# A change to a kernel

A Trainium2 kernel in raw Bass. Each change is traced through the code before it is run; then its result is given, and at the end why.

## The inputs

From the reference program:

~~~python
D_MODEL = 1024
BATCH = 1
SEQ = 256
DEPTH = 2
N_BRANCH = 4
BRANCH_WIDTH = 256
Q_BLOCK = 128
EPS = 1e-6
NEG_BIG = -1e30
DSA_HEADS = 4
DSA_HEAD_DIM = 64
DSA_Q_LATENT = 128
DSA_KV_LATENT = 128
IDX_HEADS = 8
IDX_DIM = 32
TOPK_MAX = 256
RWKV_HEADS = 4
RWKV_HEAD_DIM = 64
RWKV_LORA_W = 64
RWKV_LORA_A = 64
RWKV_LORA_G = 128
RWKV_GN_EPS = 64e-5
MLSTM_HEADS = 4
MLSTM_QK_DIM = 32
MLSTM_V_DIM = 64
MLSTM_CHUNK = 64
CONV_WIDTH = 4
GATE_SOFTCAP = 15.0
FOX_HEADS = 4
FOX_HEAD_DIM = 64
D_FF_DENSE = 2816
N_EXPERTS = 8
TOP_K_EXPERTS = 2
D_FF_EXPERT = 3584
N_DENSE_LAYERS = (DEPTH + 1) // 2
N_MOE_LAYERS = DEPTH // 2
DSA_SPLITS = (DSA_Q_LATENT, DSA_KV_LATENT, IDX_DIM, IDX_HEADS)
RWKV_WIDTH = RWKV_HEADS * RWKV_HEAD_DIM
RWKV_SPLITS = (RWKV_WIDTH, RWKV_WIDTH, RWKV_WIDTH, RWKV_LORA_W, RWKV_LORA_A, RWKV_LORA_G)
FOX_SPLITS = (FOX_HEADS * FOX_HEAD_DIM,) * 3 + (FOX_HEADS,)
GATE_SPLITS = (D_MODEL,) * N_BRANCH
D_IN = sum(GROUP_SPLITS)
~~~

The reference program's inputs, by name, type and shape:

~~~text
x: float32 [1, 256, 1024]
norm_mix_g: float32 [2, 1024]
w_in: float32 [2, 1024, 6964]
dsa_g_cq: float32 [2, 128]
dsa_g_ckv: float32 [2, 128]
dsa_g_kidx: float32 [2, 32]
dsa_w_uq: float32 [2, 128, 4, 128]
dsa_w_qidx: float32 [2, 128, 8, 32]
dsa_w_uv: float32 [2, 4, 128, 64]
rwkv_mu: float32 [2, 1024]
rwkv_w0: float32 [2, 256]
rwkv_w_up: float32 [2, 64, 256]
rwkv_a0: float32 [2, 256]
rwkv_a_up: float32 [2, 64, 256]
rwkv_g_up: float32 [2, 128, 256]
rwkv_k_k: float32 [2, 256]
rwkv_k_a: float32 [2, 256]
rwkv_r_k: float32 [2, 4, 64]
rwkv_ln_g: float32 [2, 256]
rwkv_ln_b: float32 [2, 256]
mlstm_conv_w: float32 [2, 4, 256]
mlstm_conv_b: float32 [2, 256]
mlstm_b_i: float32 [2, 4]
mlstm_b_f: float32 [2, 4]
mlstm_norm_g: float32 [2, 256]
fox_b_f: float32 [2, 4]
w_branch: float32 [2, 4, 256, 1024]
w_out: float32 [2, 1024, 1024]
norm_ffn_g: float32 [2, 1024]
ffn_w1: float32 [1, 1024, 2816]
ffn_w3: float32 [1, 1024, 2816]
ffn_w2: float32 [1, 2816, 1024]
moe_router: float32 [1, 1024, 8]
moe_w1: float32 [1, 8, 1024, 3584]
moe_w3: float32 [1, 8, 1024, 3584]
moe_w2: float32 [1, 8, 3584, 1024]
final_norm_g: float32 [1024]
~~~

## The kernel

This version passes the check below. Parts that the changes do not touch are left out, as marked.

~~~python
import numpy as np
# ... lines 2 to 7 stand in the diff
P = 128
D = 1024
T = 256
TT = T // P
KC = D // P
LAYERS = 2
FF_DENSE = 2816
FF_EXPERT = 3584
EXPERTS = 8
# ... lines 17 to 77 left out
        elif s in GROUPS or s.startswith("out"):
# ... lines 79 to 91 left out
RING = 6
PIECE = 2048
MIX_PIECES = sum(2 if (s in GROUPS or s.startswith("out")) else 1 if s.startswith("br") else 0 for s in SCHEDULE)
DENSE_BLOCKS = FF_DENSE // P
DENSE_GROUPS = -(-DENSE_BLOCKS // 4)
DENSE_PIECES = 4 * DENSE_GROUPS + DENSE_BLOCKS // 2
EXP_GROUPS = FF_EXPERT // 512
EXP_BLOCKS = FF_EXPERT // P
EXP_PIECES = 4 * EXP_GROUPS + EXP_BLOCKS // 2
FIRST_DENSE = MIX_PIECES
# ... lines 102 to 107 stand in the diff
        out[name] = (at, n)
        at += n
    return out, at
CONST, N_CONST = _columns([("ident", 128), ("pair_ones", 128), ("pair_mean", 128), ("negtri", 128), ("masks", 256),
                           ("level", 768), ("ident64", 64), ("reset", 256), ("ones", 256), ("before", 128),
                           ("iota", 256), ("pick", 8), ("eps", 1), ("gn_eps", 1), ("one", 1), ("is_f", 1), ("is_i", 1)])
SMALL, N_SMALL = _columns([("w_uq", 512), ("w_qidx", 256), ("w_uv", 256), ("wa_up", 256), ("g_up", 256), ("router", 64),
                           ("g_mix", 8), ("g_ffn", 8), ("mu", 8), ("w0", 2), ("a0", 2), ("k_k", 2), ("k_a", 2), ("r_k", 2),
                           ("ln_g", 2), ("ln_b", 2), ("conv_w", 8), ("conv_b", 2), ("gate_b", 1)])
ROW, N_ROW = _columns([("g_cq", 128), ("g_ckv", 128), ("g_kidx", 32), ("ml_g", 256)])
def constants():
    c = np.zeros((P, N_CONST), np.float32)
    i, j = np.arange(P)[:, None], np.arange(P)[None, :]
    def put(name, value):
        at, n = CONST[name]
# ... lines 123 to 145 left out
def build(nc, x_in, stream, small_in, row_in, const_in, final_in, out):
    sems = {}
    def sem(name):
        if name not in sems:
            sems[name] = nc.alloc_semaphore(name)
        return sems[name]
    def sb(name, shape):
        return nc.alloc_sbuf_tensor(name, shape, F32)
# ... lines 154 to 167 stand in the diff
        return const[:, at:at + n]
    def s_(l, name):
        at, n = SMALL[name]
        return small[l][:, at:at + n]
    def r_(l, name):
        at, n = ROW[name]
        return row[l][:, at:at + n]
    top = [0]
    def area(*shape):
        n = int(np.prod(shape))
        a = arena[:, top[0]:top[0] + n]
        top[0] += n
        assert top[0] <= ARENA, top[0]
        if len(shape) == 2:
            a = a.rearrange("p (a b) -> p a b", a=shape[0])
        if len(shape) == 3:
            a = a.rearrange("p (a b c) -> p a b c", a=shape[0], b=shape[1])
        if len(shape) == 4:
            a = a.rearrange("p (a b c d) -> p a b c d", a=shape[0], b=shape[1], c=shape[2])
        return a
# ... lines 188 to 218 left out
    top[0] = shared
# ... lines 220 to 235 left out
    Zm = area(8, T)
    bon = area(2, T)
    Ys, Yc, Yq = Wf, t0, cml
# ... lines 239 to 249 stand in the diff
    yexp = area(D)
    rank = area(TT, EXPERTS + 1)
    took = area(TT, EXPERTS + 1)
# ... lines 253 to 261 stand in the diff
        return pb[EP_BANK[name]][:, :].rearrange("p (a b) -> p a b", a=512 // n)
    def bank(name):
        return pb[EP_BANK[name]]
    def full(eng, l, name):
        b = EP_BANK[name]
        eng.wait_ge(sem(f"bank{b}_full"), l * len(EP_IN_BANK[b]) + EP_NO[name] + 1)
    def drained(eng, l, name):
        b = EP_BANK[name]
        eng.wait_ge(sem(f"bank{b}_free"), l * len(EP_IN_BANK[b]) + EP_NO[name] + 1)
    def freed(name):
        return sem(f"bank{EP_BANK[name]}_free")
    def begin(eng, l, name):
        b = EP_BANK[name]
        before = l * len(EP_IN_BANK[b]) + EP_NO[name]
# ... lines 276 to 279 left out
    HEADS = [(h, h // 2, slice(64 * (h % 2), 64 * (h % 2) + 64)) for h in range(4)]
    def tsl(tt):
        return slice(tt * P, tt * P + P)
    ctx_block = nc.Block()
# ... lines 284 to 307 stand in the diff
        sp.wait_ge(sem("out_ready"), 1)
        sp.dma_start(out.rearrange("b (t p) d -> p (b t) d", p=P), xn[:, :, :]).then_inc(sem("out_stored"), 16)
        sp.wait_ge(sem("out_stored"), 16)
    @block.tensor
    def _(pe):
        mm = nc.tensor.matmul
        pend = [0]
        ident = c_("ident")
        def smm(o, lhsT, rhs, start, stop):
            ins = mm(o, lhsT, rhs, start=start, stop=stop)
            if pend[0]:
                ins.then_inc(sem("piece_used"), pend[0])
                pend[0] = 0
            return ins
        def arrived(n):
            pe.wait_ge(sem(f"piece{n % RING}_in"), 16 * (n // RING + 1))
        def slot(n):
            return ring[:, n % RING, :].rearrange("p (k n) -> p k n", k=4)
        def slot2(n):
            return ring[:, n % RING, :].rearrange("p (k n) -> p k n", k=2)
        nxt = [0]
        def tm_group(outs, lhs, n0, at=0, width=512):
# ... lines 330 to 335 left out
                        ins.then_inc(sem("piece_used"), 1)
            return ins
        def fm_block(o, n0, at, width, last=False):
# ... lines 339 to 343 left out
                    ins.then_inc(sem("piece_used"), 1)
# ... lines 345 to 355 left out
        def z_group(l, step):
            n0 = nxt[0]
# ... lines 358 to 373 left out
                            ins.then_inc(sem("piece_used"), 1)
# ... lines 375 to 387 left out
                            ins.then_inc(sem("piece_used"), 1)
# ... lines 389 to 417 left out
        def out_group(l, half):
            n0 = nxt[0]
# ... lines 420 to 430 left out
                        ins.then_inc(sem("piece_used"), 1)
# ... lines 432 to 591 left out
        def rw_tr(l):
            def turn(ep, src):
# ... lines 594 to 657 left out
        def rw_state(l):
# ... lines 659 to 667 left out
            for c in range(2):
                cs = slice(64 * c, 64 * c + 64)
                begin(pe, l, f"rP{c}")
                for h, blk, ps in HEADS:
                    for tt in range(TT):
                        at = (blk * 2 + tt) * 64
# ... lines 674 to 676 left out
            for c in range(2):
                cs = slice(64 * c, 64 * c + 64)
                begin(pe, l, f"rG{c}")
                for h, blk, ps in HEADS:
                    for tt in range(TT):
                        at = (blk * 2 + tt) * 64
# ... lines 683 to 722 left out
        def mixer(l):
            nxt[0] = FIRST_MIX[l]
            for step in SCHEDULE:
# ... lines 726 to 782 left out
                elif step == "rw_state":
                    rw_state(l)
                elif step == "rw_Y":
# ... lines 786 to 824 stand in the diff
        dense()
        mixer(1)
        def route():
            drained(pe, 1, "norm_ffn1")
# ... lines 829 to 836 left out
            mm(pb[5][:, E1:2 * E1], c_("ones")[:, 0:P], took[:, 0, :], start=True, stop=False)
            mm(pb[5][:, E1:2 * E1], c_("before"), took[:, 1, :], start=False, stop=True)
            mm(pb[5][:, 2 * E1:3 * E1], c_("ones")[:, 0:P], took[:, 0, :], start=True, stop=False)
            mm(pb[5][:, 2 * E1:3 * E1], c_("ones")[:, 0:P], took[:, 1, :], start=False, stop=True).then_inc(sem("ranks"), 1)
        def gather(tag):
            for b in range(2):
# ... lines 843 to 874 stand in the diff
                    if g >= 1:
                        pe.wait_ge(sem(tag + "actT"), e * EXP_GROUPS + g)
                    for j in range(4):
                        ins = nc.tensor.transpose(pb[6][:, j * P:j * P + P], act[:, g % 2, j * P:j * P + P], ident)
                    ins.then_inc(sem(tag + "turned"), 1)
                def scatter(tt):
# ... lines 881 to 888 stand in the diff
                pe.wait_ge(sem(tag + "yexp"), e + 1)
                scatter(0)
                up(1)
                turn(0)
                scatter(1)
# ... lines 894 to 919 stand in the diff
                        pe.wait_ge(sem(tag + "added"), EXPERTS * 4 + half + 1)
                    mm(pb[4 + half][:, :], pickT[:, tsl(tt)], yexp[:, half * 512:half * 512 + 512], start=True, stop=True)\
                        .then_inc(sem(tag + "scattered"), 1)
        route()
        experts("main_", FIRST_EXPERT)
        pe.wait_ge(sem("over_known"), 1)
# ... lines 926 to 932 stand in the diff
        done = [0]
        def link(ins):
            done[0] += 1
            ins.then_inc(sem("act_chain"), 1)
            act_e.wait_ge(sem("act_chain"), done[0])
        def norm_stats(l, j):
# ... lines 939 to 943 left out
            a(stat[:, 2:4], stat[:, 0:2], ACT.Sqrt, bias=c_("eps"), scale=1.0 / D).then_inc(sem("norm_std"), 1)
        def evac_hT(l, step, gains):
            for b in range(2):
                full(act_e, l, f"{step}{b}")
                for kk in range(2):
                    k = 2 * b + kk
                    ins = a(hT[:, k, :], pb[b][:, kk * T:kk * T + T], ACT.Copy, scale=gains[:, k:k + 1] if gains is not None else 1.0)
                ins.then_inc(freed(f"{step}{b}"), 1)
# ... lines 952 to 962 left out
        def evac_probsT(l, eps):
            for i, ep in enumerate(eps):
                full(act_e, l, ep)
                a(probsT[:, 4 * i:4 * i + 4, :].rearrange("p a b -> p (a b)"), bank(ep)[:, :], ACT.Copy).then_inc(freed(ep), 1)
        def step_act(l, s):
            if s == "norm_mix":
                norm_stats(l, 2 * l)
# ... lines 970 to 976 stand in the diff
                full(act_e, l, s + "a")
                a(conv_in[:, :, 3:], bank2(s + "a"), ACT.Copy).then_inc(freed(s + "a"), 1)
            elif s == "z_lat":
                full(act_e, l, s + "a")
                a(z_lat[:, 0, :], bank(s + "a")[:, :], ACT.Copy).then_inc(freed(s + "a"), 1)
            elif s == "z_mvo":
                full(act_e, l, s + "a")
                a(z_mvo[:, 0, :], bank(s + "a")[:, :], ACT.Copy).then_inc(freed(s + "a"), 1)
            elif s == "z_fox":
                full(act_e, l, s + "a")
                a(foxq, bank2(s + "a"), ACT.Copy, scale=64 ** -0.5).then_inc(freed(s + "a"), 1)
            elif s == "z_rw0":
                full(act_e, l, s + "a")
                a(Zr[:, 0:2, 1:], bank2(s + "a"), ACT.Copy).then_inc(freed(s + "a"), 1)
            elif s == "z_rw1":
                full(act_e, l, s + "a")
                a(Zr[:, 4:6, 1:], bank2(s + "a"), ACT.Copy).then_inc(freed(s + "a"), 1)
            elif s[:4] == "gate":
                b, half = int(s[4]), int(s[5])
# ... lines 996 to 1038 left out
                a(g_tmp[0:96, :], g_exp[0:96, :], ACT.Ln, bias=const[0:96, CONST["one"][0]:CONST["one"][0] + 1]).then_inc(sem("gates_ln"), 1)
# ... lines 1040 to 1088 left out
            elif s == "rw_x0":
                for i in range(2):
                    full(act_e, l, f"rX0_{i}")
                    a(X[:, 4 * i:4 * i + 4, :].rearrange("p a b -> p (a b)"), bank(f"rX0_{i}")[:, :], ACT.Copy).then_inc(freed(f"rX0_{i}"), 1)
            elif s[:4] == "rw_m" and s[4:].isdigit():
                j = int(s[4])
                for i in range(2):
                    full(act_e, l, f"rZ{j}_{i}")
                    a(Z[:, 4 * i:4 * i + 4, :].rearrange("p a b -> p (a b)"), bank(f"rZ{j}_{i}")[:, :], ACT.Copy).then_inc(freed(f"rZ{j}_{i}"), 1)
            elif s == "rw_app":
                full(act_e, l, "rLkV")
                a(ALV[:, :, 64:128], bank("rLkV")[:, :].rearrange("p (q v) -> p q v", q=8), ACT.Copy).then_inc(freed("rLkV"), 1)
                for i in range(2):
                    full(act_e, l, f"rXA{i}")
                    a(XALV[:, 4 * i:4 * i + 4, :].rearrange("p a b -> p (a b)"), bank(f"rXA{i}")[:, :], ACT.Copy).then_inc(freed(f"rXA{i}"), 1)
            elif s == "rw_Y":
                full(act_e, l, "rY")
                a(Ys.rearrange("p a b -> p (a b)"), bank("rY")[:, :], ACT.Copy).then_inc(freed("rY"), 1)
            elif s == "rw_gn":
                act_e.wait_ge(sem("rw_yc"), l + 1)
# ... lines 1109 to 1114 stand in the diff
        act_e.wait_ge(sem("small_in"), 32 * LAYERS)
        act_e.wait_ge(sem("x_in"), 16)
        for l in range(LAYERS):
# ... lines 1118 to 1157 stand in the diff
        link(ins)
        a(stat[:, 2:4], stat[:, 0:2], ACT.Sqrt, bias=c_("eps"), scale=1.0 / D).then_inc(sem("norm_std"), 1)
    @block.vector
    def _(ve):
# ... lines 1162 to 1167 left out
        def tt_(o, i0, i1, op):
            return v.tensor_tensor(o, i0, i1, op)
        def ts(o, i0, s1, op0, s2=None, op1=ALU.bypass):
# ... lines 1171 to 1176 stand in the diff
            for tt in range(TT):
                ts(xn[:, tt, :], x[:, tt, :], stat[:, 4 + tt:5 + tt], ALU.mult).then_inc(sem("normed"), 1)
        def evac_hT(l, step, gains):
            for b in range(2, 4):
                full(ve, l, f"{step}{b}")
                for kk in range(2):
                    k = 2 * b + kk
                    if gains is None:
                        ins = v.tensor_copy(hT[:, k, :], pb[b][:, kk * T:kk * T + T])
                    else:
                        ins = ts(hT[:, k, :], pb[b][:, kk * T:kk * T + T], gains[:, k:k + 1], ALU.mult)
                ins.then_inc(freed(f"{step}{b}"), 1)
        def row_max(l, eps, max_sem, nmax):
            for i, ep in enumerate(eps):
                tt = i // 2
                full(ve, l, ep)
                first = 2 * (i % 2) if ep[0] == "d" else i % 2
                step = 1 if ep[0] == "d" else 2
                at = nmax + 4 * tt + first
                v.reduce_max(stat[:, at:at + step + 1:step], bank2(ep)[:, :, 0:P * (tt + 1)], AX.X, negate=True).then_inc(sem(max_sem), 1)
# ... lines 1197 to 1205 left out
        def step_vec(l, s):
            if s == "norm_mix":
                norm_rows(2 * l)
                evac_hT(l, s, s_(l, "g_mix"))
                v.memset(conv_in[:, :, 0:3], 0.0)
# ... lines 1211 to 1217 stand in the diff
                full(ve, l, s + "b")
                link(v.tensor_copy(z_idx, bank(s + "b")[:, T:T + 80].rearrange("p (a b) -> p a b", a=TT)))
                ts(g_pre[0:96, :], bank(s + "b")[0:96, 0:T], s_(l, "gate_b")[0:96, :], ALU.add).then_inc(freed(s + "b"), 1)
# ... lines 1221 to 1334 left out
            elif s == "ml_D":
                for i in range(3):
# ... lines 1337 to 1339 left out
                    at = 80 + 4 * tt + (0 if i == 0 else 2 * (i - 1))
# ... lines 1341 to 1436 left out
                v.tensor_copy(stat[:, 131:132], c_("one")).then_inc(sem("rw_alv"), 1)
# ... lines 1438 to 1444 left out
            elif s == "rw_state":
# ... lines 1446 to 1451 left out
                last = Wf.rearrange("p a (n c) -> p a n c", c=64)[:, :, :, 63]
# ... lines 1453 to 1471 left out
                v.tensor_copy(stat[:, 132:133], c_("one")).then_inc(sem("rw_yc"), 1)
# ... lines 1473 to 1480 left out
            elif s[:2] == "br":
                bi = int(s[2])
                for half in range(2):
                    for tt, ep in ((0, f"br{bi}{half}a"), (1, f"br{bi}{half}b")):
                        cols = slice(half * 512, half * 512 + 512)
# ... lines 1486 to 1500 left out
            elif s[:3] == "out":
                half = int(s[3])
                for tt, ep in ((0, s + "a"), (1, s + "b")):
                    cols = slice(half * 512, half * 512 + 512)
                    full(ve, l, ep)
                    tt_(x[:, tt, cols], x[:, tt, cols], bank(ep)[:, :], ALU.add).then_inc(freed(ep), 1)
                if half == 1:
                    drained(ve, l, "out1b")
                    v.tensor_copy(stat[:, 133:134], c_("one")).then_inc(sem("x_done"), 1)
        ve.wait_ge(sem("const_in"), 16)
        ve.wait_ge(sem("small_in"), 32 * LAYERS)
        ve.wait_ge(sem("x_in"), 16)
        for l in range(LAYERS):
# ... lines 1514 to 1522 stand in the diff
                        cols = slice(half * 512, half * 512 + 512)
                        ins = tt_(x[:, tt, cols], x[:, tt, cols], pb[4 + 2 * tt + half][:, :], ALU.add)
                ins.then_inc(sem("x_done"), 1)
        E1 = EXPERTS + 1
        v.memset(took[:, :, :], 0.0)
# ... lines 1528 to 1532 left out
        for tt in range(TT):
# ... lines 1534 to 1543 left out
        v.tensor_copy(stat[:, 134:135], c_("one")).then_inc(sem("top2_gap"), 1)
        for tt in range(TT):
# ... lines 1546 to 1553 left out
        for tt in range(TT):
            ins = tt_(rtmp[:, tt, 0:8], took[:, tt, 0:8], rtmp[:, tt, 56:64], ALU.subtract)
        link(ins)
        for tt in range(TT):
            ins = ts(weight[:, tt, 0:8], rtmp[:, tt, 0:8], rtmp[:, tt, 37:38], ALU.mult)
        link(ins)
        for tt in range(TT):
            ins = stt(weight[:, tt, 0:8], rtmp[:, tt, 56:64], rtmp[:, tt, 36:37], weight[:, tt, 0:8], ALU.mult, ALU.add)
        link(ins)
        ve.wait_ge(sem("ranks"), 1)
        link(v.tensor_copy(rank[:, :, :], pb[5][:, 0:2 * E1].rearrange("p (t e) -> p t e", t=TT)))
        link(v.tensor_reduce(over[:, 0:1], pb[5][:, 2 * E1:3 * E1], AX.X, ALU.max))
# ... lines 1566 to 1624 stand in the diff
        link(v.reciprocal(stat[:, 4:6], stat[:, 2:4]))
        ve.wait_ge(sem("final_in"), 16)
        for tt in range(TT):
            ins = stt(xn[:, tt, :], x[:, tt, :], stat[:, 4 + tt:5 + tt], final_g, ALU.mult, ALU.mult)
        ins.then_inc(sem("out_ready"), 1)
    @block.gpsimd
    def _(gp):
# ... lines 1632 to 1649 left out
def lay_out(inputs):
# ... lines 1651 to 1685 left out
    def put(l, name, value, rows_=slice(None)):
        at, width = SMALL[name]
# ... lines 1688 to 1698 left out
        for name, src in (("w0", "rwkv_w0"), ("a0", "rwkv_a0"), ("k_k", "rwkv_k_k"), ("k_a", "rwkv_k_a"),
                          ("r_k", "rwkv_r_k"), ("ln_g", "rwkv_ln_g"), ("ln_b", "rwkv_ln_b"), ("conv_b", "mlstm_conv_b")):
            put(l, name, f[src][l].reshape(2, P).T)
        put(l, "conv_w", f["mlstm_conv_w"][l].reshape(8, P).T)
        for at, src in ((0, "mlstm_b_i"), (32, "mlstm_b_f"), (64, "fox_b_f")):
# ... lines 1704 to 1718 left out
~~~

## The check

Each version is built for the chip and then run in the instruction-level simulator with its race detector on. The run must end, and the outputs must be finite and agree with the reference within bounds. A version can fail by a data race, a semaphore race, a deadlock, NaN or inf, wrong values, a read of memory that it has not written, or a refusal by the build. The simulator fills memory that was never written with NaN and refuses most reads of bytes that still belong to an earlier tile.

## Change 1, to the kernel above

~~~diff
--- before.py
+++ after.py
@@ -2,6 +2,7 @@
 import concourse.bass as bass
 import concourse.mybir as mybir
 F32 = mybir.dt.float32
+F32R = mybir.dt.float32r
 ALU = mybir.AluOpType
 ACT = mybir.ActivationFunctionType
 AX = mybir.AxisListType
@@ -102,6 +103,8 @@
 FIRST_MIX = [0, MIX_PIECES + DENSE_PIECES]
 FIRST_EXPERT = 2 * MIX_PIECES + DENSE_PIECES
 PIECES = FIRST_EXPERT + EXPERTS * EXP_PIECES
+SPLIT = 3
+SPLIT_RANGES = [(FIRST_DENSE, DENSE_PIECES), (FIRST_EXPERT, EXPERTS * EXP_PIECES)]
 def _columns(spec):
     at, out = 0, {}
     for name, n in spec:
@@ -154,14 +157,39 @@
     ring = sb("ring", [P, RING, PIECE])
     x = sb("resid", [P, TT, D])
     xn = sb("xn", [P, TT, D])
-    hT = sb("hT", [P, KC, T])
     const = sb("consts", [P, N_CONST])
     small = [sb(f"smalls{l}", [P, N_SMALL]) for l in range(LAYERS)]
     row = [sb(f"rows{l}", [P, N_ROW]) for l in range(LAYERS)]
     stat = sb("stat", [P, 256])
     over_i = nc.alloc_sbuf_tensor("over_i", [P, 1], mybir.dt.int32)
+    slab_at = -(-nc.sbuf_base // 32) * 32
+    SLAB = (nc.sbuf_top - slab_at) // 32 * 8
+    nc.alloc_sbuf_tensor("slab", [P, SLAB], F32)
+    placed = [0]
+    def place(name, shape, dtype):
+        n = int(np.prod(shape[1:]))
+        t = nc.alloc_sbuf_tensor_at(name, shape, dtype, offset=slab_at + 4 * placed[0])
+        placed[0] += n
+        assert placed[0] <= SLAB, (name, placed[0], SLAB)
+        return t
     ARENA = 27400
-    arena = sb("arena", [P, ARENA])
+    arena = place("arena", [P, ARENA], F32)
+    hT = place("hT", [P, KC, T], F32)
+    placed[0] = 0
+    w_h = place("w_h", [P, SPLIT, PIECE], F32R)
+    w_l = place("w_l", [P, SPLIT, PIECE], F32R)
+    phase = placed[0]
+    hT_h = place("hT_h", [P, KC, T], F32R)
+    hT_l = place("hT_l", [P, KC, T], F32R)
+    denseT_h = place("denseT_h", [P, DENSE_BLOCKS, T], F32R)
+    denseT_l = place("denseT_l", [P, DENSE_BLOCKS, T], F32R)
+    dsil = place("dsil", [P, 4, T], F32)
+    placed[0] = phase
+    actT_h = place("actT_h", [P, EXP_BLOCKS, P], F32R)
+    actT_l = place("actT_l", [P, EXP_BLOCKS, P], F32R)
+    hsel_h = place("hsel_h", [P, KC, P], F32R)
+    hsel_l = place("hsel_l", [P, KC, P], F32R)
+    experts_at = placed[0]
     pb = [nc.alloc_psum_tensor(f"bank{i}", [P, 512], F32) for i in range(8)]
     def c_(name):
         at, n = CONST[name]
@@ -239,11 +267,9 @@
     rwkv_top = top[0]
     top[0] = max(attn_top, rwkv_top)
     mtmp = area(512)
-    top[0] = 0
-    actT = area(EXP_BLOCKS, P)
+    top[0] = experts_at
     sil = area(2, 512)
     act = area(2, 512)
-    hsel = area(KC, P)
     pickT = area(T)
     pick = area(TT, P)
     pickg = area(TT, P)
@@ -253,9 +279,6 @@
     weight = area(TT, EXPERTS + 1)
     rtmp = area(TT, 64)
     over = area(8)
-    top[0] = 0
-    denseT = area(DENSE_BLOCKS, T)
-    dsil = area(4, T)
     assert top[0] < ARENA - D
     final_g = arena[:, ARENA - D:ARENA]
     def bank2(name, n=T):
@@ -284,24 +307,41 @@
     block = ctx_block.__enter__()
     @block.sync
     def _(sp):
+        def load(n, i=None):
+            step = 0 if i is None else i * RING
+            if n >= RING:
+                split_before = 0
+                is_split = False
+                for at, count in SPLIT_RANGES:
+                    if n - RING >= at + count:
+                        split_before += count
+                    elif n - RING >= at:
+                        split_before += n - RING - at
+                        is_split = True
+                if is_split:
+                    sp.wait_ge(sem("split_lo"), step + (split_before + 1))
+                else:
+                    sp.wait_ge(sem("piece_used"), step + (n - RING + 1))
+            src = stream[n] if i is None else stream[bass.ds(step + n, 1)].rearrange("a p n -> (a p) n")
+            sp.dma_start(ring[:, n % RING, :], src).then_inc(sem(f"piece{n % RING}_in"), 16)
         for n in range(RING):
-            sp.dma_start(ring[:, n, :], stream[n]).then_inc(sem(f"piece{n}_in"), 16)
-        whole = PIECES // RING
-        with sp.Fori(1, whole) as i:
-            for s in range(RING):
-                sp.wait_ge(sem("piece_used"), i * RING + (s + 1 - RING))
-                sp.dma_start(ring[:, s, :], stream[bass.ds(i * RING + s, 1)].rearrange("a p n -> (a p) n"))\
-                  .then_inc(sem(f"piece{s}_in"), 16)
-        for n in range(whole * RING, PIECES):
-            sp.wait_ge(sem("piece_used"), n + 1 - RING)
-            sp.dma_start(ring[:, n % RING, :], stream[n]).then_inc(sem(f"piece{n % RING}_in"), 16)
+            load(n)
+        edges = sorted({at + d + RING for at, count in SPLIT_RANGES for d in (0, count)} | {RING})
+        for lo, hi in zip(edges, edges[1:]):
+            hi = min(hi, PIECES)
+            rounds = (hi - lo) // RING
+            with sp.Fori(0, rounds) as i:
+                for s in range(RING):
+                    load(lo + s, i)
+            for n in range(lo + rounds * RING, hi):
+                load(n)
         sp.wait_ge(sem("over_known"), 1)
         more = sp.value_load(over_i[0:1, 0:1], min_val=0, max_val=1)
         with sp.If(more > 0):
             with sp.Fori(0, EXPERTS) as e:
                 for j in range(EXP_PIECES):
-                    n = FIRST_EXPERT + EXPERTS * EXP_PIECES + j
-                    sp.wait_ge(sem("piece_used"), e * EXP_PIECES + (n + 1 - RING))
+                    n = PIECES + j
+                    sp.wait_ge(sem("split_lo"), e * EXP_PIECES + (DENSE_PIECES + EXPERTS * EXP_PIECES + j + 1 - RING))
                     sp.dma_start(ring[:, n % RING, :],
                                  stream[bass.ds(e * EXP_PIECES + (FIRST_EXPERT + j), 1)].rearrange("a p n -> (a p) n"))\
                       .then_inc(sem(f"piece{n % RING}_in"), 16)
@@ -786,39 +826,48 @@
                     rw_Y(l)
                 elif step == "rw_gn":
                     rw_gn(l)
+        def parts(o, lhs, rhs, first, last):
+            (lh, ll), (rh, rl) = lhs, rhs
+            a = smm(o, lh, rh, first, False)
+            smm(o, lh, rl, False, False)
+            return a, smm(o, ll, rh, False, last)
+        def wparts(n, k, width, cols):
+            return tuple(w[:, n % SPLIT, :].rearrange("p (k n) -> p k n", n=width)[:, k, cols] for w in (w_h, w_l))
         def dense():
-            drained(pe, 0, "norm_ffn1")
             drained(pe, 0, "norm_ffn3")
             for g in range(DENSE_GROUPS):
-                n0 = FIRST_DENSE + 4 * g
+                base = 0 if g % 2 else 4
                 blocks = range(4 * g, min(4 * g + 4, DENSE_BLOCKS))
-                for b in blocks:
-                    if b >= 4:
-                        pe.wait_ge(sem("dense_act"), b - 3)
-                    for w in range(2):
+                for w in range(2):
+                    n0 = FIRST_DENSE + 4 * g + 2 * w
+                    for b in blocks:
+                        if w == 0 and b >= 8:
+                            pe.wait_ge(sem("dense_mul"), b - 7)
                         for k in range(KC):
-                            if k % 4 == 0:
-                                arrived(n0 + 2 * w + k // 4)
-                            ins = smm(pb[b % 4][:, w * T:w * T + T], slot(n0 + 2 * w + k // 4)[:, k % 4, (b % 4) * P:(b % 4) * P + P],
-                                      hT[:, k, :], k == 0, k == KC - 1)
-                            if b == blocks[-1] and w == 1 and k == 0:
-                                ins.then_inc(sem("piece_used"), 2)
-                            if b == blocks[-1] and w == 1 and k == 4:
-                                ins.then_inc(sem("piece_used"), 1)
-                    ins.then_inc(sem("dense_up"), 1)
-                pend[0] = 1
+                            if b == blocks[0] and k % 4 == 0:
+                                pe.wait_ge(sem("split_lo"), n0 - FIRST_DENSE + k // 4 + 1)
+                            c = (b - 4 * g) * P
+                            first, last = parts(pb[base + b % 4][:, w * T:w * T + T], wparts(n0 + k // 4, k % 4, 512, slice(c, c + P)),
+                                                (hT_h[:, k, :], hT_l[:, k, :]), k == 0, k == KC - 1)
+                            if b == blocks[-1] and k == 4:
+                                first.then_inc(sem("piece_used"), 1)
+                        if w == 1:
+                            last.then_inc(sem("dense_up"), 1)
+                    pend[0] = 1
             for c in range(DENSE_BLOCKS // 2):
                 n = FIRST_DENSE + 4 * DENSE_GROUPS + c
-                arrived(n)
+                pe.wait_ge(sem("split_lo"), 4 * DENSE_GROUPS + c + 1)
+                if c == 0:
+                    pe.wait_ge(sem("dense_mul"), 4 * (DENSE_GROUPS - 1))
                 pe.wait_ge(sem("dense_act"), 2 * c + 2)
                 for k in range(2):
                     b = 2 * c + k
                     for tt in range(TT):
                         for half in range(2):
-                            ins = smm(pb[4 + 2 * tt + half][:, :], denseT[:, b, tsl(tt)], slot2(n)[:, k, half * 512:half * 512 + 512],
-                                      b == 0, b == DENSE_BLOCKS - 1)
+                            _, last = parts(pb[4 + 2 * tt + half][:, :], (denseT_h[:, b, tsl(tt)], denseT_l[:, b, tsl(tt)]),
+                                            wparts(n, k, D, slice(half * 512, half * 512 + 512)), b == 0, b == DENSE_BLOCKS - 1)
                 pend[0] = 1
-            ins.then_inc(sem("dense_down"), 1)
+            last.then_inc(sem("dense_down"), 1)
         pe.wait_ge(sem("const_in"), 16)
         pe.wait_ge(sem("small_in"), 32 * LAYERS)
         mixer(0)
@@ -843,32 +892,35 @@
                 for j in range(4):
                     k = 4 * b + j
                     for tt in range(TT):
-                        ins = mm(pb[4 + b][:, j * P:j * P + P], xn[:, tt, k * P:k * P + P], pick[:, tt, :], start=tt == 0, stop=tt == 1)
+                        ins = mm(pb[2 + b][:, j * P:j * P + P], xn[:, tt, k * P:k * P + P], pick[:, tt, :], start=tt == 0, stop=tt == 1)
                 ins.then_inc(sem(tag + "gathered"), 1)
             for tt in range(TT):
                 ins = nc.tensor.transpose(pb[7][:, tsl(tt)], pickg[:, tt, :], ident)
             ins.then_inc(sem(tag + "gathered"), 1)
         def experts(tag, first):
+            split0 = DENSE_PIECES + first - FIRST_EXPERT
             pe.wait_ge(sem(tag + "ready"), 1)
             pe.wait_ge(sem(tag + "pick"), 1)
             gather(tag)
+            for half in range(2):
+                ins = mm(pb[4 + half][:, :], yexp[:, 0:P], yexp[:, 0:512], start=True, stop=True)
+            ins.then_inc(sem(tag + "down"), 1)
             with pe.Fori(0, EXPERTS) as e:
                 def up(g):
                     for w in range(2):
                         n0 = first + 4 * g + 2 * w
                         b = 2 * (g % 2) + w
-                        if w == 0:
-                            if g >= 2:
-                                pe.wait_ge(sem(tag + "act"), e * EXP_GROUPS + (g - 1))
+                        if w == 0 and g >= 2:
+                            pe.wait_ge(sem(tag + "act"), e * EXP_GROUPS + (g - 1))
                         for k in range(KC):
                             if k % 4 == 0:
-                                n = n0 + k // 4
-                                pe.wait_ge(sem(f"piece{n % RING}_in"), e * (16 * EXP_PIECES // RING) + 16 * (n // RING + 1))
-                            ins = smm(pb[b][:, :], hsel[:, k, :], slot(n0 + k // 4)[:, k % 4, :], k == 0, k == KC - 1)
+                                pe.wait_ge(sem("split_lo"), e * EXP_PIECES + (split0 + 4 * g + 2 * w + k // 4 + 1))
+                            a, last = parts(pb[b][:, :], (hsel_h[:, k, :], hsel_l[:, k, :]),
+                                            wparts(n0 + k // 4, k % 4, 512, slice(0, 512)), k == 0, k == KC - 1)
                             if k == 4:
-                                ins.then_inc(sem("piece_used"), 1)
+                                a.then_inc(sem("piece_used"), 1)
                         if w == 1:
-                            ins.then_inc(sem(tag + "up"), 1)
+                            last.then_inc(sem(tag + "up"), 1)
                         pend[0] = 1
                 def turn(g):
                     pe.wait_ge(sem(tag + "act"), e * EXP_GROUPS + (g + 1))
@@ -881,8 +933,8 @@
                     for half in range(2):
                         if tt == 1:
                             pe.wait_ge(sem(tag + "added"), e * 4 + (half + 1))
-                        ins = mm(pb[4 + half][:, :], pickT[:, tsl(tt)], yexp[:, half * 512:half * 512 + 512], start=True, stop=True)
-                        ins.then_inc(sem(tag + "scattered"), 1)
+                        mm(pb[4 + half][:, :], pickT[:, tsl(tt)], yexp[:, half * 512:half * 512 + 512], start=True, stop=True)\
+                            .then_inc(sem(tag + "scattered"), 1)
                 pend[0] = 1
                 pe.wait_ge(sem(tag + "hsel"), e + 1)
                 up(0)
@@ -894,26 +946,25 @@
                 for g in range(2, EXP_GROUPS):
                     up(g)
                     turn(g - 1)
+                pe.wait_ge(sem(tag + "pick"), e + 2)
+                pe.wait_ge(sem(tag + "pickT"), e + 1)
+                gather(tag)
                 turn(EXP_GROUPS - 1)
                 pe.wait_ge(sem(tag + "added"), e * 4 + 4)
                 for c in range(EXP_BLOCKS // 2):
                     n = first + 4 * EXP_GROUPS + c
-                    pe.wait_ge(sem(f"piece{n % RING}_in"), e * (16 * EXP_PIECES // RING) + 16 * (n // RING + 1))
+                    pe.wait_ge(sem("split_lo"), e * EXP_PIECES + (split0 + 4 * EXP_GROUPS + c + 1))
                     if c % 2 == 0:
                         pe.wait_ge(sem(tag + "actT"), e * EXP_GROUPS + (c // 2 + 1))
                     for k in range(2):
                         b = 2 * c + k
                         for half in range(2):
-                            ins = smm(pb[4 + half][:, :], actT[:, b, :], slot2(n)[:, k, half * 512:half * 512 + 512],
-                                      b == 0, b == EXP_BLOCKS - 1)
+                            _, last = parts(pb[4 + half][:, :], (actT_h[:, b, :], actT_l[:, b, :]),
+                                            wparts(n, k, D, slice(half * 512, half * 512 + 512)), b == 0, b == EXP_BLOCKS - 1)
                     pend[0] = 1
-                ins.then_inc(sem(tag + "down"), 1)
-                pe.wait_ge(sem(tag + "yexp"), e + 2)
-                pe.wait_ge(sem(tag + "pick"), e + 2)
-                pe.wait_ge(sem(tag + "pickT"), e + 1)
-                gather(tag)
+                last.then_inc(sem(tag + "down"), 1)
             pend[0] = 0
-            pe.wait_ge(sem(tag + "hsel"), EXPERTS + 1)
+            pe.wait_ge(sem(tag + "yexp"), EXPERTS + 1)
             for tt in range(TT):
                 for half in range(2):
                     if tt == 1:
@@ -926,7 +977,7 @@
         more = pe.value_load(over_i[0:1, 0:1], min_val=0, max_val=1)
         with pe.If(more > 0):
             pend[0] = 1
-            experts("over_", FIRST_EXPERT + EXPERTS * EXP_PIECES)
+            experts("over_", PIECES)
     @block.scalar
     def _(act_e):
         a = nc.scalar.activation
@@ -970,7 +1021,15 @@
                 evac_hT(l, s, s_(l, "g_mix"))
             elif s == "norm_ffn":
                 norm_stats(l, 2 * l + 1)
-                evac_hT(l, s, s_(l, "g_ffn"))
+                if l == 0:
+                    for b in range(4):
+                        full(act_e, l, f"{s}{b}")
+                        for kk in range(2):
+                            k = 2 * b + kk
+                            a(hT_h[:, k, :], pb[b][:, kk * T:kk * T + T], ACT.Copy, scale=s_(l, "g_ffn")[:, k:k + 1])\
+                                .then_inc(sem("hT_high"), 1)
+                else:
+                    evac_hT(l, s, s_(l, "g_ffn"))
             elif s == "mrg_tr":
                 evac_hT(l, s, None)
             elif s == "z_ml":
@@ -1109,6 +1168,11 @@
                 a(Yq, Yc, ACT.Square).then_inc(sem("rw_ysq"), 1)
                 full(act_e, l, "rVar")
                 a(lw.rearrange("p a b -> p (a b)"), bank("rVar")[:, :], ACT.Sqrt, bias=c_("gn_eps")).then_inc(freed("rVar"), 1)
+        def split_hi(count, n, e=None):
+            turn = 0 if e is None else e * (16 * EXP_PIECES // RING)
+            act_e.wait_ge(sem(f"piece{n % RING}_in"), turn + 16 * (n // RING + 1))
+            act_e.wait_ge(sem("piece_used"), (0 if e is None else e * EXP_PIECES) + (n - SPLIT + 1))
+            a(w_h[:, n % SPLIT, :], ring[:, n % RING, :], ACT.Copy).then_inc(sem("split_hi"), 1)
         hT_flat = [hT[:, 4 * tt:4 * tt + 4, :].rearrange("p a b -> p (a b)") for tt in range(TT)]
         kkn_std, kkn_max = cum, cml
         act_e.wait_ge(sem("const_in"), 16)
@@ -1118,40 +1182,69 @@
             for s in SCHEDULE:
                 step_act(l, s)
             if l == 0:
-                for b in range(DENSE_BLOCKS):
-                    act_e.wait_ge(sem("dense_up"), b + 1)
-                    if b >= 4:
-                        act_e.wait_ge(sem("dense_act"), b - 3)
-                    a(dsil[:, b % 4, :], pb[b % 4][:, 0:T], ACT.Silu).then_inc(sem("dense_silu"), 1)
+                def dense_silu(g):
+                    for b in range(4 * g, min(4 * g + 4, DENSE_BLOCKS)):
+                        act_e.wait_ge(sem("dense_up"), b + 1)
+                        if b >= 4:
+                            act_e.wait_ge(sem("dense_act"), b - 3)
+                        a(dsil[:, b % 4, :], pb[(0 if g % 2 else 4) + b % 4][:, 0:T], ACT.Silu).then_inc(sem("dense_silu"), 1)
+                def dense_high(g):
+                    for b in range(4 * g, min(4 * g + 4, DENSE_BLOCKS)):
+                        act_e.wait_ge(sem("dense_mul"), b + 1)
+                        a(denseT_h[:, b, :], dsil[:, b % 4, :], ACT.Copy).then_inc(sem("dense_high"), 1)
+                for n in range(DENSE_PIECES):
+                    split_hi(n, FIRST_DENSE + n)
+                    g = n // 4
+                    if 1 <= g <= DENSE_GROUPS and n % 4 == 0:
+                        dense_silu(g - 1)
+                    if 1 <= g <= DENSE_GROUPS and n % 4 == 1:
+                        dense_high(g - 1)
         act_e.wait_ge(sem("top2_gap"), 1)
         a(rtmp[:, :, 34:35], rtmp[:, :, 33:34], ACT.Exp).then_inc(sem("top2_exp"), 1)
-        def experts_act(tag):
+        def experts_act(tag, first):
             act_e.wait_ge(sem(tag + "ready"), 1)
             g_ffn = s_(1, "g_ffn")
-            def hsel_evac(count3):
+            def hsel_high(count):
                 for b in range(2):
-                    act_e.wait_ge(sem(tag + "gathered"), count3(b + 1))
+                    act_e.wait_ge(sem(tag + "gathered"), count(b + 1))
                     for j in range(4):
                         k = 4 * b + j
-                        ins = a(hsel[:, k, :], pb[4 + b][:, j * P:j * P + P], ACT.Copy, scale=g_ffn[:, k:k + 1])
-                ins.then_inc(sem(tag + "hsel"), 1)
-            hsel_evac(lambda n: n)
+                        a(hsel_h[:, k, :], pb[2 + b][:, j * P:j * P + P], ACT.Copy, scale=g_ffn[:, k:k + 1]).then_inc(sem(tag + "hsel_high"), 1)
+            hsel_high(lambda n: n)
             with act_e.Fori(0, EXPERTS) as e:
-                for g in range(EXP_GROUPS):
+                def hi(j):
+                    split_hi(None, first + j, e)
+                def silu(g):
                     act_e.wait_ge(sem(tag + "up"), e * EXP_GROUPS + (g + 1))
                     if g >= 2:
                         act_e.wait_ge(sem(tag + "act"), e * EXP_GROUPS + (g - 1))
                     a(sil[:, g % 2, :], pb[2 * (g % 2)][:, :], ACT.Silu).then_inc(sem(tag + "silu"), 1)
+                def actT_high(g):
+                    act_e.wait_ge(sem(tag + "turned"), e * EXP_GROUPS + (g + 1))
+                    a(actT_h[:, 4 * g:4 * g + 4, :].rearrange("p a b -> p (a b)"), pb[6][:, :], ACT.Copy).then_inc(sem(tag + "actT_high"), 1)
+                for g in range(EXP_GROUPS + 1):
+                    hi(4 * g)
+                    if g >= 1:
+                        silu(g - 1)
+                    if g >= 2:
+                        actT_high(g - 2)
+                    hi(4 * g + 1)
                     if g == 2:
                         act_e.wait_ge(sem(tag + "scattered"), e * 4 + 4)
                         act_e.wait_ge(sem(tag + "gathered"), e * 3 + 3)
                         a(pickT, pb[7][:, 0:T], ACT.Copy).then_inc(sem(tag + "pickT"), 1)
-                hsel_evac(lambda n: e * 3 + (3 + n))
-        experts_act("main_")
+                    if g < EXP_GROUPS:
+                        hi(4 * g + 2)
+                        hi(4 * g + 3)
+                hsel_high(lambda n: e * 3 + (3 + n))
+                actT_high(EXP_GROUPS - 1)
+                for j in range(4 * EXP_GROUPS + 2, EXP_PIECES):
+                    hi(j)
+        experts_act("main_", FIRST_EXPERT)
         act_e.wait_ge(sem("over_known"), 1)
         more = act_e.value_load(over_i[0:1, 0:1], min_val=0, max_val=1)
         with act_e.If(more > 0):
-            experts_act("over_")
+            experts_act("over_", PIECES)
         act_e.wait_ge(sem("x_done"), 2 * LAYERS)
         for tt in range(TT):
             ins = a(hT_flat[tt], x[:, tt, :], ACT.Square, accum_out=stat[:, tt:tt + 1])
@@ -1171,6 +1264,9 @@
             return v.tensor_scalar(o, i0, s1, s2, op0, op1)
         def stt(o, i0, s, i1, op0, op1, **k):
             return v.scalar_tensor_tensor(out=o, in0=i0, scalar=s, in1=i1, op0=op0, op1=op1, **k)
+        def split_lo(count, n, e=None):
+            ve.wait_ge(sem("split_hi"), (0 if e is None else e * EXP_PIECES) + (count + 1))
+            tt_(w_l[:, n % SPLIT, :], ring[:, n % RING, :], w_h[:, n % SPLIT, :].bitcast(F32), ALU.subtract).then_inc(sem("split_lo"), 1)
         def norm_rows(j):
             ve.wait_ge(sem("norm_std"), j + 1)
             link(v.reciprocal(stat[:, 4:6], stat[:, 2:4]))
@@ -1211,7 +1307,16 @@
                 v.memset(Zr[:, :, 0:1], 0.0)
             elif s == "norm_ffn":
                 norm_rows(2 * l + 1)
-                evac_hT(l, s, s_(l, "g_ffn"))
+                if l == 0:
+                    for b in range(4):
+                        for kk in range(2):
+                            k = 2 * b + kk
+                            ve.wait_ge(sem("hT_high"), k + 1)
+                            ins = stt(hT_l[:, k, :], pb[b][:, kk * T:kk * T + T], s_(l, "g_ffn")[:, k:k + 1],
+                                      hT_h[:, k, :].bitcast(F32), ALU.mult, ALU.subtract)
+                        ins.then_inc(freed(f"{s}{b}"), 1)
+                else:
+                    evac_hT(l, s, s_(l, "g_ffn"))
             elif s == "mrg_tr":
                 evac_hT(l, s, None)
             elif s == "z_ml":
@@ -1514,9 +1619,22 @@
             for s in SCHEDULE:
                 step_vec(l, s)
             if l == 0:
-                for b in range(DENSE_BLOCKS):
-                    ve.wait_ge(sem("dense_silu"), b + 1)
-                    tt_(denseT[:, b, :], dsil[:, b % 4, :], pb[b % 4][:, T:2 * T], ALU.mult).then_inc(sem("dense_act"), 1)
+                def dense_mul(g):
+                    for b in range(4 * g, min(4 * g + 4, DENSE_BLOCKS)):
+                        ve.wait_ge(sem("dense_silu"), b + 1)
+                        tt_(dsil[:, b % 4, :], dsil[:, b % 4, :], pb[(0 if g % 2 else 4) + b % 4][:, T:2 * T], ALU.mult)\
+                            .then_inc(sem("dense_mul"), 1)
+                def dense_low(g):
+                    for b in range(4 * g, min(4 * g + 4, DENSE_BLOCKS)):
+                        ve.wait_ge(sem("dense_high"), b + 1)
+                        tt_(denseT_l[:, b, :], dsil[:, b % 4, :], denseT_h[:, b, :].bitcast(F32), ALU.subtract).then_inc(sem("dense_act"), 1)
+                for n in range(DENSE_PIECES):
+                    split_lo(n, FIRST_DENSE + n)
+                    g = n // 4
+                    if 1 <= g <= DENSE_GROUPS and n % 4 == 0:
+                        dense_mul(g - 1)
+                    if 1 <= g <= DENSE_GROUPS and n % 4 == 1:
+                        dense_low(g - 1)
                 ve.wait_ge(sem("dense_down"), 1)
                 for tt in range(TT):
                     for half in range(2):
@@ -1566,59 +1684,79 @@
         link(ts(over[:, 1:2], over[:, 0:1], float(P), ALU.is_gt))
         v.tensor_copy(over_i[:, 0:1], over[:, 1:2]).then_inc(sem("over_known"), 1)
         ve.wait_ge(sem("over_known"), 1)
-        def experts_vec(tag, first_slot, count0):
+        def experts_vec(tag, first_slot, first):
             iota = c_("iota")[:, first_slot:first_slot + P]
             def choose(e):
                 for tt in range(TT):
-                    r = rank[:, tt, e] if not isinstance(e, int) else rank[:, tt, e:e + 1]
-                    ts(pick[:, tt, :], iota, r, ALU.is_equal, took[:, tt, e] if not isinstance(e, int) else took[:, tt, e:e + 1], ALU.mult)
-                    ins = ts(pickg[:, tt, :], iota, r, ALU.is_equal,
-                             weight[:, tt, e] if not isinstance(e, int) else weight[:, tt, e:e + 1], ALU.mult)
+                    ts(pick[:, tt, :], iota, rank[:, tt, bass.ds(e, 1)], ALU.is_equal, took[:, tt, bass.ds(e, 1)], ALU.mult)
+                    ins = ts(pickg[:, tt, :], iota, rank[:, tt, bass.ds(e, 1)], ALU.is_equal, weight[:, tt, bass.ds(e, 1)], ALU.mult)
                 ins.then_inc(sem(tag + "pick"), 1)
             if tag == "main_":
                 v.memset(pickT[:, :], 0.0)
             v.memset(yexp[:, :], 0.0).then_inc(sem(tag + "ready"), 1)
             choose(0)
-            ve.wait_ge(sem(tag + "hsel"), 1)
-            v.tensor_copy(stat[:, 136:137], c_("one")).then_inc(sem(tag + "yexp"), 1)
+            g_ffn = s_(1, "g_ffn")
+            def hsel_low(count):
+                for k in range(KC):
+                    ve.wait_ge(sem(tag + "hsel_high"), count(k + 1))
+                    ins = stt(hsel_l[:, k, :], pb[2 + k // 4][:, (k % 4) * P:(k % 4) * P + P], g_ffn[:, k:k + 1],
+                              hsel_h[:, k, :].bitcast(F32), ALU.mult, ALU.subtract)
+                ins.then_inc(sem(tag + "hsel"), 1)
+            hsel_low(lambda k: k)
             with ve.Fori(0, EXPERTS) as e:
+                def lo(j):
+                    split_lo(DENSE_PIECES + first + j - FIRST_EXPERT, first + j, e)
+                def yexp_in():
+                    ve.wait_ge(sem(tag + "down"), e + 1)
+                    v.tensor_copy(yexp[:, 0:512], pb[4][:, :])
+                    v.tensor_copy(yexp[:, 512:1024], pb[5][:, :]).then_inc(sem(tag + "yexp"), 1)
                 def add(tt):
                     for half in range(2):
                         cols = slice(half * 512, half * 512 + 512)
                         ve.wait_ge(sem(tag + "scattered"), e * 4 + (2 * tt + half + 1))
                         tt_(x[:, tt, cols], x[:, tt, cols], pb[4 + half][:, :], ALU.add).then_inc(sem(tag + "added"), 1)
-                def turned(g):
-                    ve.wait_ge(sem(tag + "turned"), e * EXP_GROUPS + (g + 1))
-                    v.tensor_copy(actT[:, 4 * g:4 * g + 4, :].rearrange("p a b -> p (a b)"), pb[6][:, :]).then_inc(sem(tag + "actT"), 1)
-                for g in range(EXP_GROUPS):
+                def gate_up(g):
                     ve.wait_ge(sem(tag + "silu"), e * EXP_GROUPS + (g + 1))
                     tt_(act[:, g % 2, :], sil[:, g % 2, :], pb[2 * (g % 2) + 1][:, :], ALU.mult).then_inc(sem(tag + "act"), 1)
+                def actT_low(g):
+                    ve.wait_ge(sem(tag + "actT_high"), e * EXP_GROUPS + (g + 1))
+                    tt_(actT_l[:, 4 * g:4 * g + 4, :].rearrange("p a b -> p (a b)"), pb[6][:, :],
+                        actT_h[:, 4 * g:4 * g + 4, :].rearrange("p a b -> p (a b)").bitcast(F32), ALU.subtract).then_inc(sem(tag + "actT"), 1)
+                for g in range(EXP_GROUPS + 1):
+                    lo(4 * g)
+                    if g >= 1:
+                        gate_up(g - 1)
+                    if g >= 2:
+                        actT_low(g - 2)
+                    if g == 1:
+                        add(0)
+                    lo(4 * g + 1)
                     if g == 0:
-                        add(0)
-                    if g == 1:
-                        turned(0)
-                        add(1)
-                    if g >= 2:
-                        turned(g - 1)
-                turned(EXP_GROUPS - 1)
-                e1 = ve.snap(e + 1)
-                for tt in range(TT):
-                    ts(pick[:, tt, :], iota, rank[:, tt, bass.ds(e1, 1)], ALU.is_equal, took[:, tt, bass.ds(e1, 1)], ALU.mult)
-                    ins = ts(pickg[:, tt, :], iota, rank[:, tt, bass.ds(e1, 1)], ALU.is_equal, weight[:, tt, bass.ds(e1, 1)], ALU.mult)
-                ins.then_inc(sem(tag + "pick"), 1)
-                ve.wait_ge(sem(tag + "down"), e + 1)
-                v.tensor_copy(yexp[:, 0:512], pb[4][:, :])
-                v.tensor_copy(yexp[:, 512:1024], pb[5][:, :]).then_inc(sem(tag + "yexp"), 1)
+                        yexp_in()
+                    if g == 4:
+                        choose(ve.snap(e + 1))
+                    if g < EXP_GROUPS:
+                        lo(4 * g + 2)
+                        if g == 2:
+                            add(1)
+                        lo(4 * g + 3)
+                hsel_low(lambda k: e * KC + (KC + k))
+                actT_low(EXP_GROUPS - 1)
+                for j in range(4 * EXP_GROUPS + 2, EXP_PIECES):
+                    lo(j)
+            ve.wait_ge(sem(tag + "down"), EXPERTS + 1)
+            v.tensor_copy(yexp[:, 0:512], pb[4][:, :])
+            v.tensor_copy(yexp[:, 512:1024], pb[5][:, :]).then_inc(sem(tag + "yexp"), 1)
             for tt in range(TT):
                 for half in range(2):
                     cols = slice(half * 512, half * 512 + 512)
                     ve.wait_ge(sem(tag + "scattered"), EXPERTS * 4 + 2 * tt + half + 1)
                     tt_(x[:, tt, cols], x[:, tt, cols], pb[4 + half][:, :], ALU.add).then_inc(sem(tag + "added"), 1)
-        experts_vec("main_", 0, 0)
+        experts_vec("main_", 0, FIRST_EXPERT)
         more = ve.value_load(over_i[0:1, 0:1], min_val=0, max_val=1)
         with ve.If(more > 0):
             ve.wait_ge(sem("main_added"), 4 * EXPERTS + 4)
-            experts_vec("over_", P, 1)
+            experts_vec("over_", P, PIECES)
         ve.wait_ge(sem("main_added"), 4 * EXPERTS + 4)
         v.tensor_copy(stat[:, 137:138], c_("one")).then_inc(sem("x_done"), 1)
         ve.wait_ge(sem("norm_std"), 2 * LAYERS + 1)
~~~

### Trace

1. Hunks in order.
- `F32R`, `SPLIT = 3`, `SPLIT_RANGES`: new constants.
- Allocation: a `slab` tensor, with `arena`, `hT` and the float32r tensors `w_h`, `w_l`, `hT_h/l`, `denseT_h/l`, `actT_h/l`, `hsel_h/l` (and `dsil`) placed over it.
- Expert areas start at `experts_at`; `actT`, `hsel`, `denseT` leave the arena.
- SP `load` waits on `split_lo` or `piece_used`.
- PE: `parts` makes three matmuls per product; `dense` alternates bank base 4/0; `gather` moves to banks 2, 3 and ahead of `turn(6)`; dummy matmuls into banks 4, 5 raise `down`; the wait on `norm_ffn1` goes.
- ACT: `hT_h`, `split_hi`, `dense_high`, `hsel_high`, `actT_high`.
- DVE: `split_lo`, `hT_l`, `dense_mul/low`, `hsel_low`, `actT_low`, `yexp_in` inside the loop, `choose` at g == 4.

2. Placement, in fp32 words. `w_h` 0–6144, `w_l` to 12288. Dense: `hT_h` to 14336, `hT_l` to 16384, `denseT_h` to 22016, `denseT_l` to 27648, `dsil` 27648–28672; `hT` is 27400–29448. Experts: `actT_h/l` 12288–19456, `hsel_h/l` to 21504 = `experts_at`. Areas: 21504 + 1024 + 1024 + 256·3 + 1024 + 18·3 + 128 + 8 = 25516, below 26376. The slab needs arena + `hT`, the same total as before, so the space needed grows by alignment only. Do `dsil` and `denseT_l` collide with `hT`? In layer 0 the evacuation in `norm_ffn` no longer writes `hT`; the ACT use of `hT` in `norm_stats` precedes `dense_silu`, and layer 1 reaches it through `x_done`, after `dense_down`.

3. Overwriting mixer data with `w_h`. `split_hi(0)` follows ACT's own norm_ffn step, which waited on `full(norm_ffn b)`, behind the residual update. It waits `piece_used ≥ FIRST_DENSE − 2`, met once the out groups ran. The aliases are written under their own names before their reads: `w_h` by ACT, `w_l` by DVE, both before `split_lo ≥ n+1` lets PE read. float32r operands on both matmul sides come from engine writes into F32R tensors, and DVE reads them as `bitcast(F32)`; the Trainium skill ("PSUM — Partial Sum Buffer") reports float32r matmuls measured on trn2.

4. SP counts. DENSE_PIECES = 24 + 11 = 35, EXP_PIECES = 28 + 14 = 42, divisible by 6 and by 3, so `n % RING` and `n % SPLIT` repeat per expert. Segments are cut at each range edge + 6, so `is_split` is constant within a loop. Load FIRST_DENSE+6 waits `split_lo ≥ 1`: DVE read ring slot after `split_hi`, so both readers are done. First expert reuse waits 35 + 1, matching PE's `split0 = 35`. Overflow: `35 + 336 + j − 5`, consistent.

5. Dense progress. M = FIRST_DENSE. Piece n0 is released at the last block's k == 4; n0+1 by `pend` on the next matmul, which needs piece n0+2, whose `split_hi` needs piece n0−1 used. Down piece c+1 needs c−2 used. ACT `dense_silu(0)` follows `split_hi(4)` (needs piece 1 used, raised at w = 1, needing only pieces ≤ 3). `dense_silu(5)` at n = 24 needs piece 21 used: available. `dense_act ≥ 2` for c = 0 is long met. No cycle.

6. Dense banks. g = 0 writes banks 4–7, g = 1 banks 0–3. `drained(norm_ffn3)` is now DVE's last free, after `hT_high ≥ 8`, covering all four banks and both `hT` halves, so the dropped wait is replaced. Block b ≥ 8 waits `dense_mul ≥ b − 7`, the last read of that bank. During w = 1, ACT reads bank b only after `dense_up ≥ b+1`. Down into 4–7 waits `dense_mul ≥ 20`, covering g = 4. `dsil` rewrite waits `dense_act ≥ b − 3`.

7. Moved gather into banks 2, 3. Their last use is `up(5)`: ACT `silu(5)` reads bank 2, DVE `gate_up(5)` bank 3. PE runs `turn(5)` first, waiting `act ≥ 7e+6`, which follows both. `up(1)` of the next expert follows `hsel ≥ e+1`, after `hsel_low`. `hsel_h` overwrite follows `gathered`, issued behind `up(6)`; matmuls complete in program order per the Trainium skill ("TensorE: Matmul & The Clock Gate"). Bank 7 waits `pickT ≥ e+1`.

8. Do ACT and DVE meet in one bank in `hsel_high`/`hsel_low`? ACT increments `hsel_high` after every copy:
`a(hsel_h[:, k, :], pb[2 + b][:, j * P:j * P + P], ...).then_inc(sem(tag + "hsel_high"), 1)`.
DVE waits `hsel_high ≥ k+1` and reads `pb[2 + k // 4][:, (k % 4) * P:...]`. After k = 0, DVE reads bank 2 columns 0–127 while ACT reads bank 2 columns 128–255, all 128 partitions. ACT has no wait on DVE there. The same holds for k = 1, 2 and in bank 3.

9. The same shape comes earlier, at layer 0 `norm_ffn`. ACT raises `hT_high` after k = 0 (bank 0, columns 0–255) and goes straight to k = 1 (bank 0, columns 256–511). DVE waits `hT_high ≥ 1` and reads bank 0 columns 0–255 in `stt(hT_l[:, k, :], pb[b][:, kk * T:kk * T + T], ...)`. Nothing orders DVE's k = 0 read against ACT's k = 1 read. The passing `evac_hT` gave banks 0–1 to ACT and 2–3 to DVE. The Trainium skill ("PSUM — Partial Sum Buffer") states that two engines on one bank and quadrant collide, reads against reads and disjoint columns included. This is a bank conflict in all four banks.

10. Dummy matmuls. They read zeroed `yexp` after `ready`, write banks 4, 5; `yexp_in` for e = 0 waits `down ≥ 1`. Bank 5 was read by DVE for `rank` before `ready`. Scatter(0) waits `yexp ≥ e+1`; down waits `added ≥ 4e+4`. The final scatter waits `yexp ≥ 9`, raised after the loop.

11. Expert progress. `add(0)` at g = 1 needs scatter(0), after `up(0)` and `yexp_in` (g = 0). `up(1)` needs pieces 4–7; ACT `hi(6)` needs piece 3 used, carried by `pend` on `up(1)`'s first matmul. `add(1)` sits after `lo(10)`: `hi(10)` follows ACT's wait `scattered ≥ 4e+4`, needing `added` 2, met; it needs piece 7 used, raised at `up(2)` start, which needs piece 8 only. At g = 7, `hi(29)` needs piece 26 used (k == 4 of `up(6)`); `hi(30)` needs 27, carried by down c = 0, after `turn(6)` and `added`. `hsel_high` precedes `actT_high(6)`, matching PE. No cycle found.

12. `choose(e+1)` at g = 4 overwrites `pick` read by the previous gather, which `hsel_low` already followed; `pickg` transposes complete before `up` results that `gate_up` waits on. Bank 6 reads: `actT_low` follows `actT_high`, and PE waits `actT` before the next `turn`.

13. Weighing. Counts, progress and values close. The unordered ACT and DVE reads of one PSUM bank in step 9 exist on every schedule and come first; step 8 repeats them. A build refusal over float32r or aliasing is not shown by printed lines. The forecast is a PSUM bank conflict at layer 0 `norm_ffn`.

Verdict before the run: it fails with a data race (chance of passing: 22 in 100).

### Result

The version failed with a data race.

~~~text
PsumBankConflict: PSUM bank conflict (core 0): DVE READ(bank0) and the earlier Activation READ(bank0) both use PSUM bank 0, partitions 0-31, and nothing orders them: the earlier instruction is Activation instruction #126 and engine DVE is only synchronized with Activation instructions through #125.
Prior Instruction I-6397 : ACT Activation out=[dt.float32r@hT_h_53_set+256:[[2048, 128], [1, 256]]] in=[dt.float32@bank0_set+256:[[512, 128], [1, 256]], 0, dt.float32@smalls0_set+1609:[[1649, 128], [1, 1]], 0] func=ActivationFunctionType.Copy  update:S[hT_high]++1
Current Instruction I-8043 : DVE TensorScalarPtr wait:S[hT_high]>=1 out=[dt.float32r@hT_l_54_set:[[2048, 128], [1, 256]]] in=[dt.float32@bank0_set:[[512, 128], [1, 256]], dt.float32@smalls0_set+1608:[[1649, 128], [1, 1]], dt.float32@hT_h_53_set:[[2048, 128], [1, 256]]] op0=AluOpType.mult reverse0=False op1=AluOpType.subtract reverse1=False apply_transpose=False is_tensor_scalar_addr=False is_scalar_tensor_tensor=True is_tensor_tensor_scan=False negate_second_output=False 
~~~

## Trying a fix

Step 9 found this fault: DVE I-8043, released by `hT_high` at 1, reads the first half of bank 0 against Activation I-6397, the k = 1 read at offset 256. Step 8's `hsel_high` waits repeat it. DVE must wait for Activation's last read of each bank.

~~~diff
--- before.py
+++ after.py
@@ -1312,5 +1312,5 @@
                         for kk in range(2):
                             k = 2 * b + kk
-                            ve.wait_ge(sem("hT_high"), k + 1)
+                            ve.wait_ge(sem("hT_high"), 2 * b + 2)
                             ins = stt(hT_l[:, k, :], pb[b][:, kk * T:kk * T + T], s_(l, "g_ffn")[:, k:k + 1],
                                       hT_h[:, k, :].bitcast(F32), ALU.mult, ALU.subtract)
@@ -1699,5 +1699,5 @@
             def hsel_low(count):
                 for k in range(KC):
-                    ve.wait_ge(sem(tag + "hsel_high"), count(k + 1))
+                    ve.wait_ge(sem(tag + "hsel_high"), count(4 * (k // 4) + 4))
                     ins = stt(hsel_l[:, k, :], pb[2 + k // 4][:, (k % 4) * P:(k % 4) * P + P], g_ffn[:, k:k + 1],
                               hsel_h[:, k, :].bitcast(F32), ALU.mult, ALU.subtract)
~~~

The `hT_high` waits become 2, 4, 6, 8 and the `hsel_high` waits 4 and 8 within each expert, so Activation has left a bank before DVE reads it. Activation waits on no DVE read inside either loop, so no cycle arises, and the totals stay the same. The remaining risk is a later fault that this one hid, such as an overlap between `denseT_l` and `final_g`, whose load is in left-out lines. Chance of passing: 74 in 100.

The patched version passed the check.

The run bears out the conflict and accepts both waits together; the `hsel_high` hunk was not tested alone, and the patched version was not run on a chip. The patch cures the fault. It gives up the overlap of Activation's and DVE's reads inside one bank, while neighbouring banks may still overlap. The feared overlap of `denseT_l` with `final_g` did no harm in the simulator. It rested on left-out lines, as the try said.

## Why change 1 failed

The rule quoted in step 9 decides the case: two engines that use one bank and quadrant at the same time collide, reads against reads and disjoint columns included. Before the change, `evac_hT` kept ACT on banks 0–1 and DVE on banks 2–3, and ACT alone evacuated the gathered banks into `hsel`.

A chip would be harmed when the reads overlap: the page that step 9 names reports `PSUM_COLLISION` and mostly wrong data for the colliding reads (not run on a chip).

The trace in hindsight. The forecast of the trace was right. Step 9 decided it, and step 8 holds too by the same rule; its conflict lay behind the first and is removed by the patched version's second hunk. Step 2 adds wrongly: its printed areas sum to 25534, not 25516, which is still below 26376, so its conclusion stands. Step 3 rested on left-out lines: that `full(norm_ffn b)` lies "behind the residual update", and that the out groups raise `piece_used` to FIRST_DENSE − 2. The results settle the doubt in step 13: the build accepted the float32r operands and the aliased placement, and the patched version shows no deadlock or wrong values in the simulator.

To carry over. When a change lets two engines use one PSUM bank and quadrant, as ScalarE and VectorE do in this high/low split, check that waits order every access of the one against every access of the other, in either direction, even where both only read and their columns differ.
